# A change to a kernel

A Trainium2 kernel in Tile. Each change is traced through the code before it is run; then its result is given, and at the end why.

## The reference

~~~python
import jax, jax.numpy as jnp
from jax import lax
import numpy as np
D_MODEL = 1024
BATCH = 1
SEQ = 2048
DEPTH = 1
N_META = 16
ATT_HEADS = 16
HEAD_DIM = 64
ATT_WIDTH = ATT_HEADS * HEAD_DIM
POOL_WINDOWS = (2, 4, 8, 16)
POOL_GROUPS = len(POOL_WINDOWS)
POOL_WIDTH = D_MODEL
POOL_GROUP_WIDTH = POOL_WIDTH // POOL_GROUPS
MIX_WIDTH = ATT_WIDTH + POOL_WIDTH
Q_BLOCK = 128
LN_EPS = 1e-5
DEEPNORM_ALPHA = (2.0 * DEPTH) ** 0.25
DEEPNORM_BETA = (8.0 * DEPTH) ** -0.25
SPLITS = (ATT_WIDTH, 2 * ATT_WIDTH, 3 * ATT_WIDTH, 3 * ATT_WIDTH + ATT_HEADS,
          4 * ATT_WIDTH + ATT_HEADS, 4 * ATT_WIDTH + ATT_HEADS + POOL_WIDTH)
IN_COLS = 4 * ATT_WIDTH + ATT_HEADS + 2 * POOL_WIDTH
kernel_name = 'hybrid_fox_pool_deepnorm_layer'
def layer_norm(x, g, b):
    x32 = x.astype(jnp.float32)
    mu = jnp.mean(x32, axis=-1, keepdims=True)
    var = jnp.mean(jnp.square(x32 - mu), axis=-1, keepdims=True)
    y = (x32 - mu) * lax.rsqrt(var + LN_EPS) * g.astype(jnp.float32) + b.astype(jnp.float32)
    return y.astype(x.dtype)
def forgetting_attention(q, k, v, f_logit, b_forget):
    B, L, _ = q.shape
    q = q.reshape(B, L, ATT_HEADS, HEAD_DIM)
    k = k.reshape(B, L, ATT_HEADS, HEAD_DIM)
    v = v.reshape(B, L, ATT_HEADS, HEAD_DIM)
    log_f = jax.nn.log_sigmoid(f_logit.astype(jnp.float32) + b_forget.astype(jnp.float32))
    c = jnp.cumsum(log_f, axis=1)
    c_k = jnp.transpose(c, (0, 2, 1))
    key_pos = jnp.arange(L)
    scale = HEAD_DIM ** -0.5
    def attend(q_blk, c_blk, q_pos):
        s = jnp.einsum('bqhd,bkhd->bhqk', q_blk, k).astype(jnp.float32) * scale
        s = s + jnp.transpose(c_blk, (0, 2, 1))[..., :, None] - c_k[:, :, None, :]
        mask = key_pos[None, :] <= q_pos[:, None]
        s = jnp.where(mask[None, None], s, -jnp.inf)
        p = jax.nn.softmax(s, axis=-1).astype(v.dtype)
        return jnp.einsum('bhqk,bkhd->bqhd', p, v)
    o_meta = attend(q[:, :N_META], c[:, :N_META], jnp.arange(N_META))
    n_blk = (L - N_META) // Q_BLOCK
    q_blocks = jnp.moveaxis(q[:, N_META:].reshape(B, n_blk, Q_BLOCK, ATT_HEADS, HEAD_DIM), 1, 0)
    c_blocks = jnp.moveaxis(c[:, N_META:].reshape(B, n_blk, Q_BLOCK, ATT_HEADS), 1, 0)
    pos_blocks = (N_META + jnp.arange(n_blk * Q_BLOCK)).reshape(n_blk, Q_BLOCK)
    o_real = lax.map(lambda args: attend(*args), (q_blocks, c_blocks, pos_blocks))
    o_real = jnp.moveaxis(o_real, 0, 1).reshape(B, n_blk * Q_BLOCK, ATT_HEADS, HEAD_DIM)
    o = jnp.concatenate([o_meta, o_real], axis=1)
    return o.reshape(B, L, ATT_WIDTH)
def multiscale_pool(u, w_pool, pool_scale):
    B, L, _ = u.shape
    u32 = u.astype(jnp.float32)
    cs = jnp.pad(jnp.cumsum(u32, axis=1), ((0, 0), (1, 0), (0, 0)))
    t = jnp.arange(L)
    outs = []
    for gi, w in enumerate(POOL_WINDOWS):
        sl = slice(gi * POOL_GROUP_WIDTH, (gi + 1) * POOL_GROUP_WIDTH)
        csg = cs[:, :, sl]
        hi = csg[:, 1:]
        lo = jnp.pad(csg[:, :L + 1 - w], ((0, 0), (w - 1, 0), (0, 0)))
        cnt = jnp.minimum(t + 1, w).astype(jnp.float32)[None, :, None]
        outs.append((hi - lo) / cnt - u32[:, :, sl])
    d = jnp.stack(outs, axis=2)
    y = jnp.einsum('blgc,gce->blge', d, w_pool.astype(jnp.float32))
    y = y.reshape(B, L, POOL_WIDTH) * pool_scale.astype(jnp.float32)
    return y.astype(u.dtype)
def hybrid_layer(x, w_in, b_forget, w_pool, pool_scale, w_out, ln_g, ln_b):
    h = jnp.einsum('bld,dc->blc', x, w_in)
    q, k, v, f_logit, g_att, u, g_pool = jnp.split(h, SPLITS, axis=-1)
    a = forgetting_attention(q, k, v, f_logit, b_forget) * jax.nn.silu(g_att)
    p = multiscale_pool(u, w_pool, pool_scale) * jax.nn.silu(g_pool)
    y = jnp.einsum('blc,cd->bld', jnp.concatenate([a, p], axis=-1), w_out)
    return layer_norm(DEEPNORM_ALPHA * x + y, ln_g, ln_b)
def setup_inputs(seed: int = 0) -> dict:
    key = jax.random.key(seed)
    ks = jax.random.split(key, 13)
    f32 = jnp.float32
    x = jax.random.normal(ks[0], (BATCH, SEQ, D_MODEL), f32)
    meta_tokens = jax.random.normal(ks[1], (N_META, D_MODEL), f32)
    ln_in_g = 1.0 + 0.02 * jax.random.normal(ks[2], (D_MODEL,), f32)
    ln_in_b = 0.02 * jax.random.normal(ks[3], (D_MODEL,), f32)
    w_in = jax.random.normal(ks[4], (DEPTH, D_MODEL, IN_COLS), f32) * D_MODEL ** -0.5
    b_forget = (jnp.linspace(1.0, 6.0, ATT_HEADS, dtype=f32)[None, :]
                + 0.1 * jax.random.normal(ks[5], (DEPTH, ATT_HEADS), f32))
    w_pool = jax.random.normal(ks[6], (DEPTH, POOL_GROUPS, POOL_GROUP_WIDTH, POOL_GROUP_WIDTH), f32) * POOL_GROUP_WIDTH ** -0.5
    pool_scale = 1.0 + 0.1 * jax.random.normal(ks[7], (DEPTH, POOL_WIDTH), f32)
    w_out = jax.random.normal(ks[8], (DEPTH, MIX_WIDTH, D_MODEL), f32) * (MIX_WIDTH ** -0.5 * DEEPNORM_BETA)
    ln_g = 1.0 + 0.02 * jax.random.normal(ks[9], (DEPTH, D_MODEL), f32)
    ln_b = 0.02 * jax.random.normal(ks[10], (DEPTH, D_MODEL), f32)
    return {'x': x, 'meta_tokens': meta_tokens, 'ln_in_g': ln_in_g, 'ln_in_b': ln_in_b,
            'w_in': w_in, 'b_forget': b_forget, 'w_pool': w_pool, 'pool_scale': pool_scale,
            'w_out': w_out, 'ln_g': ln_g, 'ln_b': ln_b}
def reference(x, meta_tokens, ln_in_g, ln_in_b, w_in, b_forget, w_pool, pool_scale, w_out, ln_g, ln_b):
    B = x.shape[0]
    meta = jnp.broadcast_to(meta_tokens[None].astype(x.dtype), (B, N_META, D_MODEL))
    h = jnp.concatenate([meta, x], axis=1)
    h = layer_norm(h, ln_in_g, ln_in_b)
    for layer in range(DEPTH):
        h = hybrid_layer(h, w_in[layer], b_forget[layer], w_pool[layer], pool_scale[layer],
                         w_out[layer], ln_g[layer], ln_b[layer])
    return h[:, N_META:]
_drawn_inputs = setup_inputs
def setup_inputs(seed=0):
    import zlib
    import numpy as np
    out = dict(_drawn_inputs(seed))
    spreads = {}
    factors = {'meta_tokens': 8.0,
     'ln_in_g': 2.731,
     'ln_in_b': 2.931,
     'pool_scale': 3.182,
     'ln_g': 2.85,
     'ln_b': 2.921}
    for name, (base, spread) in spreads.items():
        noise = np.random.default_rng([zlib.crc32(name.encode()), seed]).standard_normal(out[name].shape)
        drawn = base * np.exp(spread * noise) if base else spread * noise
        out[name] = __import__('jax').numpy.asarray(drawn.astype(out[name].dtype))
    for name, factor in factors.items():
        out[name] = (out[name] * factor).astype(out[name].dtype)
    return out
~~~

## The kernel

This version passes the check below. Parts that the changes do not touch are left out, as marked.

~~~python
from collections import deque
from contextlib import ExitStack
import concourse.bass as bass
import concourse.tile as tile
from concourse import mybir
from concourse._compat import with_exitstack
from concourse.masks import make_identity
F32 = mybir.dt.float32
F32R = mybir.dt.float32r
BF16 = mybir.dt.bfloat16
AF = mybir.ActivationFunctionType
ALU = mybir.AluOpType
AX = mybir.AxisListType
P = 128
NM = 16
T = 2048
L = NM + T
D = 1024
KT = D // P
H = 16
DH = 64
NKT = 17
NEG = -1.0e30
EPS = 1e-5
ALPHA = 2.0 ** 0.25
WINDOWS = (2, 4, 8, 16)
CHUNKS = [(0, 416), (416, 828), (828, 1240), (1240, 1652), (1652, 2064)]
IN_ORDER = ("PE", "DVE", "Activation", "Pool")
DRAM = bass.MemoryType.DRAM
PSUM = bass.MemoryType.PSUM
def f32(ap):
    return ap.bitcast(F32)
# ... lines 33 to 53 left out
):
    nc = tc.nc
    last_on = {}
    def in_order(ins):
        raw = ins.ins
        e = str(raw.engine).split(".")[-1]
        if e in IN_ORDER:
            if e in last_on:
                tc.add_manual_dep(
                    raw, last_on[e].name,
                    mybir.DependencyInfo(mybir.DependencyClass.NoSync, mybir.DependencyReason.DATA),
                    reason="order",
                )
            last_on[e] = raw
        return ins
    class Ordered:
        def __init__(self, eng):
            self.eng = eng
        def __getattr__(self, name):
            f = getattr(self.eng, name)
            def call(*a, **k):
                return in_order(f(*a, **k))
            return call
# ... lines 77 to 85 left out
    def dma(out, in_):
        out, in_ = out[tuple(slice(None) for _ in out.shape)], in_[tuple(slice(None) for _ in in_.shape)]
        nc.sync.dma_start(
            out.bitcast(F32) if out.dtype == F32R else out, in_.bitcast(F32) if in_.dtype == F32R else in_
        )
    def mm3(ps, ah, al, bh, bl, first, last):
        mm(ps, ah, bh, start=first, stop=False)
        mm(ps, ah, bl, start=False, stop=False)
        mm(ps, al, bh, start=False, stop=last)
    def split(hi, lo, src, lo_eng=None):
        nc.scalar.copy(out=hi, in_=src)
        (lo_eng or nc.vector).tensor_tensor(out=lo, in0=src, in1=f32(hi), op=ALU.subtract)
    dram = ctx.enter_context(tc.tile_pool(name="dram", bufs=1, space=DRAM))
    def dtile(name, shape, dt):
        return dram.tile(shape, dt, tag=name, name=name)
# ... lines 101 to 118 left out
    def pool(stack, name, **k):
        if k.get("space") is not DRAM:
            k["reuse_waits"] = "tile"
        return stack.enter_context(tc.tile_pool(name=name, bufs=1, **k))
    cpool = pool(ctx, "cpool", side="right")
    ident = cpool.tile([P, P], F32, tag="ident", name="ident")
    make_identity(mk_ident, ident)
    identb = cpool.tile([P, P], BF16, tag="identb", name="identb")
    nc.vector.tensor_copy(identb, ident)
    mask_q = cpool.tile([P, P], BF16, tag="mask_q", name="mask_q")
# ... lines 129 to 133 left out
    mask_k = cpool.tile([P, P], BF16, tag="mask_k", name="mask_k")
# ... lines 135 to 139 left out
    mask_c = cpool.tile([P, NM], BF16, tag="mask_c", name="mask_c")
# ... lines 141 to 149 left out
    eps_t = cpool.tile([P, 1], F32, tag="eps_t", name="eps_t")
    nc.vector.memset(eps_t, EPS)
    bf_t = cpool.tile([H, 1], F32, tag="bf_t", name="bf_t")
    dma(bf_t, b_forget)
    psc_t = cpool.tile([P, 8], F32, tag="psc_t", name="psc_t")
    dma(psc_t, pool_scale)
    def bcast_row(dst, src):
        dma(dst, src[None, :].broadcast_to([P, D]))
    wfr = cpool.tile([P, KT, 48], F32R, tag="wfr", name="wfr")
# ... lines 159 to 161 left out
    hh = htp.tile([P, KT, L], F32R, tag="hh", name="hh")
    hl = htp.tile([P, KT, L], F32R, tag="hl", name="hl")
    psd = pool(phase_a, "psd", space=PSUM, side="right")
    def dense():
        return psd.tile([P, 512], F32, tag="d", name="d", bufs=2)
# ... lines 167 to 169 left out
    with ExitStack() as vscope:
# ... lines 171 to 173 left out
        def wslot(kind):
            if kind == "wst":
                return vpool.tile([P, 512], F32, tag="wst", name="wst", bufs=3)
            return vpool.tile([P, 512], F32R, tag=kind, name=kind, bufs=KT + 1)
        def vslot():
            return vpool.tile([P, 8 * P], F32R, tag="vs", name="vs", bufs=2)
        g_bc = lnp.tile([P, D], F32, tag="g_bc", name="g_bc")
        b_bc = lnp.tile([P, D], F32, tag="b_bc", name="b_bc")
        xts = {}
        def ln_load(i):
            n = NM if i < 0 else P
            xt = lnp.tile([P, D], F32, tag="xt", name="xt", bufs=4)
            dma(xt[:n], meta if i < 0 else x[P * i : P * (i + 1), :])
            xts[i] = xt
        def ln_norm(i):
            n = NM if i < 0 else P
            xt = xts[i]
            st = lnp.tile([P, 2, 6], F32, tag="bst", name="bst", bufs=2)
            for k in range(2):
                nc.vector.bn_stats(out=st[:n, k, :], in_=xt[:n, 512 * k : 512 * (k + 1)])
            mv = lnp.tile([P, 2], F32, tag="mv", name="mv", bufs=2)
            nc.vector.bn_aggr(out=mv[:n], in_=st[:n])
            rs = lnp.tile([P, 1], F32, tag="rs", name="rs", bufs=2)
            nc.scalar.activation(out=rs[:n], in_=mv[:n, 1:2], func=AF.Sqrt, bias=eps_t[:n])
            nc.vector.reciprocal(rs[:n], rs[:n])
            nb = lnp.tile([P, 1], F32, tag="nb", name="nb", bufs=2)
# ... lines 200 to 209 left out
        def ln_turn(i):
            n = NM if i < 0 else P
            xt = xts.pop(i)
            c0 = 0 if i < 0 else NM + P * i
            for q in range(2):
                tp = pst.tile([P, 4, P], F32, tag="tr", name="tr", bufs=2)
                for k in range(4):
                    nc.tensor.transpose(
                        tp[:, k, :n], xt[:n, P * (4 * q + k) : P * (4 * q + k + 1)], ident[:n, :n]
                    )
                dst = (slice(None), slice(4 * q, 4 * q + 4), slice(c0, c0 + n))
                split(hh[dst], hl[dst], tp[:, :, :n])
        def wv_load(half, kt):
            st = wslot("wst")
            dma(st, wv[half, kt])
            return st
        def wv_split(st):
            h_, l_ = wslot("wvh"), wslot("wvl")
            split(h_, l_, st)
            return h_, l_
# ... lines 230 to 242 left out
        def fuse_load(g, dh):
            us = []
            if dh == 0:
                us.append(wslot("wst"))
                dma(us[0].rearrange("p (k e) -> p k e", k=2), wpool[g])
            for k in range(2):
                us.append(wslot("wst"))
                dma(us[-1], wut[2 * g + k][:, 512 * dh : 512 * (dh + 1)])
            return us
        def fuse_split(us):
            r = []
            for u in us:
                h_, l_ = wslot("wvh"), wslot("wvl")
                split(h_, l_, u)
                r.append((h_, l_))
            return r
# ... lines 259 to 276 left out
        wfs = vpool.tile([P, KT, H], F32, tag="wfs", name="wfs")
# ... lines 278 to 334 left out
    def w_load(src):
        st = wq.tile([P, KT, P], F32, tag="wst", name="wst")
        dma(st, src)
        return st
    def w_slots():
        return [wq.tile([P, KT, P], F32R, tag=t, name=t, bufs=2) for t in ("wh", "wl")]
    def w_split(st):
        wh, wl = w_slots()
        split(wh, wl, st, nc.gpsimd)
        return wh, wl
    fp = pool(qscope, "fp")
    tri = fp.tile([P, 16, 8], F32, tag="tri", name="tri")
# ... lines 347 to 355 left out
    ones = fp.tile([P, 1], F32, tag="ones", name="ones")
    nc.vector.memset(ones, 1.0)
    for c0, c1 in CHUNKS:
# ... lines 359 to 363 left out
        zc = fp.tile([H, 416], F32, tag="zc", name="zc")
# ... lines 365 to 369 left out
    FW = L // 8
    zf = fp.tile([P, FW], F32, tag="zf", name="zf")
    dma(zf, fd.rearrange("h (s t) -> (h s) t", s=8))
    af = fp.tile([P, FW], F32, tag="af", name="af")
    uf = fp.tile([P, FW], F32, tag="uf", name="uf")
    lf = fp.tile([P, FW], F32, tag="lf", name="lf")
    off = fp.tile([P, 1], F32, tag="off", name="off")
# ... lines 377 to 396 left out
    def forget_end():
        tp = pst.tile([P, 4, P], F32, tag="tr", name="tr", bufs=2)
        mm(tp[:, 0, 0:1], tri.rearrange("p a b -> p (a b)"), zf[:, FW - 1 : FW], start=True, stop=True)
        nc.vector.tensor_copy(off, tp[:, 0, 0:1])
        nc.vector.tensor_scalar(
            out=zf, in0=zf, scalar1=off, scalar2=-1.0, op0=ALU.add, op1=ALU.mult
        )
        ch = fp.tile([P, FW], F32R, tag="af", name="ch")
        cl = fp.tile([P, FW], F32R, tag="uf", name="cl")
        split(ch, cl, zf)
        for t, d in ((0, ch), (1, cl)):
            dma(cd[t].rearrange("h (s t) -> (h s) t", s=8), d)
    ka = qp.tile([66, L], F32R, tag="ka", name="ka")
    qa = qp.tile([66, L], F32R, tag="qa", name="qa")
# ... lines 411 to 413 left out
    def tick():
        sched["steps"] -= 1
        if not pend:
            sched["credit"] = 0.0
            return
        sched["credit"] += max(0.3, len(pend) / max(sched["steps"], 1) if sched["tail"] else 0.0)
        while pend and sched["credit"] >= 1.0:
            sched["credit"] -= 1.0
            pend.popleft()()
    later = []
    def proj(w, c0, c1):
        ps = dense()
        for k in range(KT):
            mm3(
                ps[:, : c1 - c0], w[0][:, k], w[1][:, k], hh[:, k, c0:c1], hl[:, k, c0:c1],
                k == 0, k == KT - 1,
            )
            tick()
        if later:
            later.pop()()
        return ps[:, : c1 - c0]
    def max_piece(mx, i, p):
        lo, hi = max(112, 1024 * p), min(1024 * (p + 1), P * i + 256)
        base = 1024 * p
        def go():
            ps = psm.tile([P, 1024], F32, tag="mx", name="mx", bufs=2)
# ... lines 440 to 454 left out
    def max_end(h, mx):
        def go():
            nc.vector.tensor_tensor(
                out=mx[:, 0, 7:16], in0=mx[:, 0, 7:16], in1=mx[:, 1, 7:16], op=ALU.max
            )
            nc.vector.tensor_tensor(
                out=mx[:, 0, 15:16], in0=mx[:, 0, 15:16], in1=mx[:, 2, 15:16], op=ALU.max
            )
        def go2():
            tp = pst.tile([P, 4, P], F32, tag="tr", name="tr", bufs=2)
            nc.tensor.transpose(tp[:NM, 0, :], mx[:, 0, :], ident)
            mh = qp.tile([NM, P], F32R, tag="mh", name="mh")
            ml = qp.tile([NM, P], F32R, tag="ml", name="ml")
            nc.scalar.activation(out=mh, in_=tp[:NM, 0, :], func=AF.Copy, scale=-1.0)
            nc.vector.scalar_tensor_tensor(
                out=ml, in0=tp[:NM, 0, :], scalar=-1.0, in1=f32(mh),
                op0=ALU.mult, op1=ALU.subtract,
            )
            dma(md[h][0], mh)
            dma(md[h][1], ml)
        return [nothing, go, nothing, nothing, go2]
    def qk_job(h, w, mid):
        mx = qp.tile([P, 3, NM], F32, tag="mxs", name="mxs", bufs=2)
# ... lines 478 to 480 left out
        for ci, (c0, c1) in enumerate(CHUNKS):
# ... lines 482 to 487 left out
            lo = qp.tile([P, 416], F32R, tag="lo", name="lo", bufs=2)
# ... lines 489 to 510 left out
    def gp_job(c, w, mid):
        for j in range(4):
            ps = proj(w, NM + 512 * j, NM + 512 * (j + 1))
            if j == 0:
                sg = qp.tile([P, T], F32, tag="sg", name="sg")
            nc.scalar.activation(out=sg[:, 512 * j : 512 * (j + 1)], in_=ps, func=AF.Silu)
            if j == 1:
                mid()
        sg_cur[0] = sg
    def ga_job(c, w, mid):
        for j in range(4):
            ps = proj(w, NM + 512 * j, NM + 512 * (j + 1))
            st = wq.tile([P, 512], F32, tag="gst", name="gst", bufs=2)
            nc.scalar.activation(out=st, in_=ps, func=AF.Silu)
            dma(gd[c][:, 512 * j : 512 * (j + 1)], st)
            if j == 1:
                mid()
    def u_job(c, w, mid):
# ... lines 529 to 531 left out
        for ci, (c0, c1) in enumerate(CHUNKS):
            n = c1 - c0
            ps = proj(w, c0, c1)
            u = qp.tile([P, NM + 416], F32, tag="u", name="u", bufs=2)
# ... lines 536 to 539 left out
                nc.scalar.copy(out=u[:, 0:NM], in_=prev[:, prev_n : prev_n + NM])
            prev, prev_n = u, n
            s = u
            k = 1
            while k < win:
                first = first + k
                tag = "s" if 2 * k < win else "sl"
                nx = qp.tile([P, NM + 416], F32, tag=tag, name="s", bufs=2)
                nc.gpsimd.tensor_tensor(
                    out=nx[:, first : NM + n], in0=s[:, first : NM + n],
                    in1=s[:, first - k : NM + n - k], op=ALU.add,
                )
                s = nx
                k *= 2
            o0 = 2 * NM if c0 == 0 else NM
            t0 = c0 + o0 - NM - NM
            m = NM + n - o0
            def finish(s=s, u=u, n=n, o0=o0, t0=t0, m=m):
                nc.vector.scalar_tensor_tensor(
                    out=s[:, o0 : NM + n], in0=s[:, o0 : NM + n], scalar=1.0 / win,
                    in1=u[:, o0 : NM + n], op0=ALU.mult, op1=ALU.subtract,
                )
                nc.vector.scalar_tensor_tensor(
                    out=s[:, o0 : NM + n], in0=s[:, o0 : NM + n], scalar=psc_t[:, c : c + 1],
                    in1=sg[:, t0 : t0 + m], op0=ALU.mult, op1=ALU.mult,
                )
                ph = qp.tile([P, 416], F32R, tag="ph", name="ph", bufs=2)
                pl = qp.tile([P, 416], F32R, tag="pl", name="pl", bufs=2)
                split(ph[:, :m], pl[:, :m], s[:, o0 : NM + n], nc.gpsimd)
                dma(xmix["p", "h"][c, :, t0 : t0 + m], ph[:, :m])
                dma(xmix["p", "l"][c, :, t0 : t0 + m], pl[:, :m])
            later.append(finish)
            if ci == 1:
                mid()
    others = []
    for c in range(8):
        others.append((gp_job, c, wgp[c]))
        others.append((u_job, c, None))
    for c in range(8):
        others.append((ga_job, c, wga[c]))
    jobs = [others.pop(0), others.pop(0)]
    for h in range(H):
        jobs.append((qk_job, h, wqk[h]))
        while len(others) > 3 and 24 - len(others) < 2 + (h + 1) * 19 // 15:
            jobs.append(others.pop(0))
    jobs += others
    last_qk = max(n for n, j in enumerate(jobs) if j[0] is qk_job)
    sched["tail"] = False
    def fetch(n):
        if n < len(jobs) and jobs[n][2] is not None:
            return w_load(jobs[n][2])
        return None
    def ready(n, st):
        if st is not None:
            return w_split(st)
        w = w_slots()
        for t in range(2):
            dma(w[t], wupd[jobs[n][1]][t])
        return w
    cur = ready(0, fetch(0))
    state = {"st": fetch(1)}
    def nothing():
        pass
    pend.extend([nothing] * 3 + [forget_chain] + [nothing] * 5 + [forget_end])
    def run_jobs(n0, n1):
        for n in range(n0, n1):
            fn, a, _ = jobs[n]
            def mid():
                if n + 1 < len(jobs):
                    state["w"] = ready(n + 1, state["st"])
                    state["st"] = fetch(n + 2)
            w = state.get("w") or cur
            if fn is not qk_job:
                m = n
                steps = 0
                while m < len(jobs) and jobs[m][0] is not qk_job:
                    steps += 40 if jobs[m][0] is u_job else 32
                    m += 1
                sched["steps"] = steps + KT
                sched["tail"] = True
            fn(a, w, mid)
    run_jobs(0, last_qk + 2)
    while pend:
        pend.popleft()()
    qscope.close()
    scope_t.close()
    scope_m.close()
    phase_b = ExitStack()
    kvs = [pool(phase_b, "kv0"), None]
    pss = pool(phase_b, "pss", space=PSUM)
    kas, kbs, vts = [], [], []
    def kv_set(pl, s):
        ka = pl.tile([68, L], F32R, tag=f"ka{s}", name="ka")
        kb = pl.tile([P, L], F32R, tag=f"kb{s}", name="kb")
        vt = pl.tile([P, NKT - 1, P + 2], F32R, tag=f"vt{s}", name="vt")
        vc = pl.tile([P, 4, P + 2], F32R, tag=f"vc{s}", name="vc")
        nc.gpsimd.memset(f32(ka[0:2, :]), 1.0)
        nc.gpsimd.memset(f32(vc[96:P]), 0.0)
        for v in (vt, vc):
            nc.gpsimd.memset(f32(v[:, :, P : P + 2]), 1.0)
        kas.append(ka)
        kbs.append(kb)
        vts.append((vt, vc))
    kv_set(kvs[0], 0)
    zo = kvs[0].tile([P, DH + 2], F32R, tag="zo", name="zo")
    nc.vector.memset(f32(zo[:, 0:DH]), 0.0)
    nc.vector.memset(f32(zo[:, DH:]), 1.0)
    NQ = 3
    qas = []
    for s in range(NQ):
        qa = kvs[0].tile([68, 512], F32R, tag=f"qa{s}", name="qa")
        nc.vector.memset(f32(qa[0:4, :]), 1.0)
        qas.append(qa)
    loaded = {h: 0 for h in range(H)}
    def load_kv(h, i):
        ka, kb, (vt, vc) = kas[h % 2], kbs[h % 2], vts[h % 2]
        half, h8 = divmod(h, 8)
        if i == loaded[h]:
            loaded[h] += 1
            c0, c1 = 512 * i + (NM if i else 0), 512 * (i + 1) + NM
            dma(ka[2:4, c0:c1], cd[:, h, c0:c1])
            dma(ka[4:68, c0:c1], khd[h][:, c0:c1])
            dma(kb[0:DH, c0:c1], khd[h][:, c0:c1])
            dma(kb[DH:P, c0:c1], lod[h][DH:P, c0:c1])
            dma(vt[:, 4 * i : 4 * i + 4, 0:P], vd[half][h8, :, 4 * i : 4 * i + 4, :])
            dma(vc[P - NM : P, i, 0:P], vd[half][h8, :NM, 4 * i + 4, :])
    seqn = [(h, j) for h in range(H - 2) for j in range(4)]
    seqn += [(h, j) for j in range(3, -1, -1) for h in (H - 2, H - 1)]
    NB = len(seqn)
    qt = {}
    def load_q(n):
        h, j = seqn[n]
        qa = qas[n % NQ]
        qb = kvs[0].tile([P, 512], F32R, tag="qb", name="qb", bufs=NQ)
        sl = slice(NM + 512 * j, NM + 512 * (j + 1))
        dma(qa[0:2, :], md[h][:, 4 * j : 4 * j + 4, :].rearrange("a t q -> a (t q)"))
        dma(qa[4:68, :], qhd[h][:, sl])
        dma(qb[0:DH, :], lod[h][0:DH, sl])
        dma(qb[DH:P, :], qhd[h][:, sl])
        qt[n] = (qa, qb)
    last_use = {h: max(n for n, t in enumerate(seqn) if t[0] == h) for h in range(H)}
    first_use = {h: min(n for n, t in enumerate(seqn) if t[0] == h) for h in range(H)}
    kvq = deque()
    for n, (h, j) in enumerate(seqn):
        kvq.extend((h, i) for i in range(4) if i <= j and (h, i) not in kvq)
    fetched = [0]
    def prefetch(n, nv):
        k = 0
        while kvq:
            h, i = kvq[0]
            near = any(t[0] == h and t[1] >= i for t in seqn[n : n + 2])
            if h >= 2 and last_use[h - 2] >= nv or (k and not near) or first_use[h] > n + 5:
                break
            load_kv(h, i)
            kvq.popleft()
            k += 1
        while fetched[0] < min(NB, n + 3):
            load_q(fetched[0])
            fetched[0] += 1
    load_kv(0, 0)
    load_q(0)
    fetched[0] = 1
    kvq.popleft()
    run_jobs(last_qk + 2, len(jobs))
    phase_a.close()
    phase_w = ExitStack()
    bw = pool(phase_w, "bw", side="right")
    gt = pool(phase_w, "gt", side="right")
    psd1 = pool(phase_b, "psd1", space=PSUM)
    pso = pool(phase_b, "pso", space=PSUM)
    bp = pool(phase_b, "bp")
    kv_set(bp, 1)
    wsl = {}
    def wo_load(pl, half, n, k):
        st = pl.tile([P, 512], F32, tag="wst", name="wst", bufs=4)
        dma(st, wout[8 * half + k, :, 512 * n : 512 * (n + 1)])
        return st
    def wo_split(pl, half, n, k, st, eng=None):
        wh = pl.tile([P, 512], F32R, tag="wh", name="wh", bufs=KT)
        wl = pl.tile([P, 512], F32R, tag="wl", name="wl", bufs=KT)
        split(wh, wl, st, eng)
        wsl[half, n, k] = (wh, wl)
    def load_x(pl, half, tt, bufs=2):
        xs = []
        for part in "hl":
            t = pl.tile([P, 8, P], F32R, tag="x" + part, name="x" + part, bufs=bufs)
            dma(t, xmix[half, part][:, :, P * tt : P * (tt + 1)].rearrange("c p t -> p c t"))
            xs.append(t)
        return xs
    def wo_task(args):
        def a():
            st = wo_load(bw, *args)
            todo_late.append((state["round"] + 2, lambda: wo_split(bw, *args, st, nc.gpsimd)))
        return a
    wtasks = deque(wo_task((1, 0, k)) for k in range(KT))
    todo_late = deque()
    def out_tiles(half, n, tiles, base, scale, after_w):
        nxt = load_x(bw, "ap"[half], tiles[0])
        while (half, n, KT - 1) not in wsl:
            yield 0
        yield 0
        yield 0
        for i, tt in enumerate(tiles):
            xs = nxt
            if i + 1 < len(tiles):
                nxt = load_x(bw, "ap"[half], tiles[i + 1])
            ht = bw.tile([P, 512], F32, tag="ht", name="ht", bufs=2)
            sl = (slice(P * tt, P * (tt + 1)), slice(512 * n, 512 * (n + 1)))
            dma(ht, base[sl])
            ps = psd1.tile([P, 512], F32, tag="d", name="d", bufs=1)
            for k in range(KT):
                wh, wl = wsl[half, n, k]
                for t, (a, b) in enumerate(((0, wh), (0, wl), (1, wh))):
                    last = k == KT - 1 and t == 2
                    mm(ps, xs[a][:, k], b, start=k == 0 and t == 0, stop=last)
                    if t == 2 and i + 1 == len(tiles) and after_w:
                        wtasks.append(wo_task((*after_w, k)))
                    if not last:
                        yield 1
            yt = bw.tile([P, 512], F32, tag="yt", name="yt", bufs=2)
            nc.vector.scalar_tensor_tensor(
                out=yt, in0=ht, scalar=scale, in1=ps, op0=ALU.mult, op1=ALU.add
            )
            dma(yd[sl], yt)
            yield 2
    EARLY = [12, 13, 14, 15]
    order = [4 * j + i for j in range(2, -1, -1) for i in range(4)] + EARLY
    first_x = []
    def out_proj():
        yield from out_tiles(1, 0, range(16), hd, ALPHA, (1, 1))
        yield from out_tiles(1, 1, range(16), hd, ALPHA, (0, 0))
        while (KT - 1, 3) not in gated:
            yield 0
        yield from out_tiles(0, 0, EARLY, yd, 1.0, None)
        for tt in order[:2]:
            while (KT - 1, tt // 4) not in gated:
                yield 0
            first_x.append(load_x(bw, "a", tt))
    filler = out_proj()
    filled = [0]
    def fill(n, force=False):
        while n > 0:
            r = next(filler, None)
            if not r:
                return
            filled[0] += 1
            n -= 1
            if r == 2 and not force:
                return
    def units(j):
        full = [(kt, 0, 512) for kt in range(4 * j)]
        us = [full[a : a + 2] for a in range(0, 4 * j, 2)]
        us.append([(4 * j, 0, 512), (4 * j + 1, 112, 400)])
        us.append([(4 * j + 2, 240, 272), (4 * j + 3, 368, 144), (4 * j + 4, 496, 16)])
        return us
    araw = {}
    gated = set()
    post = []
    def after(d, fn):
        state["id"] = state.get("id", 0) + 1
        post.append((state["round"] + d, state["id"], fn))
    def chunk_end(p, j):
        sl = slice(512 * j, 512 * (j + 1))
        st = gt.tile([P, 8], F32, tag="st", name="st", bufs=2)
        dma(st, sd[p][:, sl].rearrange("a (b c) -> a b c", c=8))
        def s1():
            nc.vector.reciprocal(st, st)
            dma(rd[p][:, sl].rearrange("a (b c) -> a b c", c=8), st)
            rb = gt.tile([P, 512], F32, tag="rb", name="rb", bufs=2)
            for e in range(2):
                dma(rb[DH * e : DH * (e + 1), :], rd[p][e : e + 1, sl].broadcast_to([DH, 512]))
            sg = gt.tile([P, 512], F32, tag="sg", name="sg", bufs=2)
            dma(sg, gd[p][:, sl])
            def s2():
                a = araw.pop((p, j))
                for t in (rb, sg):
                    nc.gpsimd.tensor_tensor(out=a, in0=a, in1=t, op=ALU.mult)
                def s3():
                    ah = gt.tile([P, 512], F32R, tag="ah", name="ah", bufs=2)
                    al = gt.tile([P, 512], F32R, tag="al", name="al", bufs=2)
                    nc.vector.tensor_copy(out=ah, in_=a)
                    nc.gpsimd.tensor_tensor(out=al, in0=a, in1=f32(ah), op=ALU.subtract)
                    dma(xmix["a", "h"][p, :, sl], ah)
                    dma(xmix["a", "l"][p, :, sl], al)
                    gated.add((p, j))
                after(2, s3)
            after(4, s2)
        after(5, s1)
    seq = []
    for n, (h, j) in enumerate(seqn):
        us = units(j)
        for i, u in enumerate(us):
            seq.append((n, i, u, len(us)))
    units_state = {}
    units_tu = {}
    accs = {}
    def emit_s(m):
        n, i, u, nu = seq[m]
        h, j = seqn[n]
        qa, qb = qt[n]
        ka, kb = kas[h % 2], kbs[h % 2]
        ps = pss.tile([P, 1024], F32, tag="s", name="s", bufs=2)
        off = 0
        places = []
        for kt, q0, w in u:
            o = ps[:, off : off + w]
            ks = slice(P * kt, P * (kt + 1))
            if w == NM:
                ks = slice(P * kt - P + NM, P * kt + NM)
            diag = kt >= 4 * j
            places.append((kt, q0, w, off))
            off += w
            mm(o, ka[:, ks], qa[:, q0:512], start=True, stop=False)
            mm(o, kb[:, ks], qb[:, q0:512], start=False, stop=not diag)
            if diag:
                m0 = 16 if kt == 4 * j else 0
                mw = min(P, m0 + w) - m0
                mask = mask_c if w == NM else mask_k[:, m0 : m0 + mw]
                mm(o[:, 0:mw], identb, mask, start=False, stop=True)
        ph = bp.tile([P, 1024], F32R, tag="ph", name="ph", bufs=3)
        pl = bp.tile([P, 1024], F32R, tag="pl", name="pl", bufs=3)
        nc.scalar.activation(out=ph[:, :off], in_=ps[:, :off], func=AF.Exp)
        nc.scalar.activation(out=ps[:, :off], in_=ps[:, :off], func=AF.Exp)
        units_state[m] = (ph, pl, places)
        late_pl[m] = (ps, ph, pl, off)
        if i < 2 * j:
            if i == 0:
                accs[n] = bp.tile([P, 512], F32, tag="acc", name="acc", bufs=2)
                tu = accs[n]
            else:
                tu = bp.tile([P, 512], F32, tag="tu", name="tu", bufs=3)
            nc.gpsimd.tensor_tensor(
                out=tu, in0=f32(ph[:, 0:512]), in1=f32(ph[:, 512:1024]), op=ALU.add
            )
            units_tu[m] = tu
    def emit_pl(m):
        n, i, u, nu = seq[m]
        h, j = seqn[n]
        if 3 <= i <= 2 * j + 1:
            nc.vector.tensor_tensor(out=accs[n], in0=accs[n], in1=units_tu.pop(m - 2), op=ALU.add)
            if i == 2 * j + 1:
                th = bp.tile([P, 512], F32R, tag="th", name="th")
                tl = bp.tile([P, 512], F32R, tag="tl", name="tl")
                nc.vector.tensor_copy(out=th, in_=accs[n])
                nc.vector.tensor_tensor(out=tl, in0=accs[n], in1=f32(th), op=ALU.subtract)
                accs[n] = (th, tl)
        ps, ph, pl, off = late_pl.pop(m)
        nc.vector.tensor_tensor(
            out=pl[:, :off], in0=ps[:, :off], in1=f32(ph[:, :off]), op=ALU.subtract
        )
    late_pl = {}
    xy = {}
    def emit_pv(m):
        n, i, u, nu = seq[m]
        h, j = seqn[n]
        vt, vc = vts[h % 2]
        ph, pl, places = units_state.pop(m)
        if i == 0:
            xy[0] = pso.tile([P, 512], F32, tag="x", name="xo", bufs=2)
            xy[1] = pso.tile([P, 512], F32, tag="y", name="yo", bufs=1)
        xo, yo = xy[0], xy[1]
        last_u = i == nu - 1
        np_ = len(places)
        full = i < 2 * j
        for idx, (kt, q0, w, off) in enumerate(places):
            first = i == 0 and idx == 0
            sl = slice(off, off + w)
            rows, v = (slice(96, P), vc[:, j]) if w == NM else (slice(0, P), vt[:, kt])
            mm(
                xo[:, q0:512], v[rows, 0:P], ph[rows, sl],
                start=first, stop=last_u and idx == np_ - 1,
            )
            if not full:
                mm(yo[0 : DH + 2, q0:512], zo[rows], ph[rows, sl], start=first, stop=False)
        if last_u and j:
            for t in accs.pop(n):
                mm(yo[0 : DH + 2, :], zo, t, start=False, stop=False)
        for idx, (kt, q0, w, off) in enumerate(places):
            rows, v = (slice(96, P), vc[:, j]) if w == NM else (slice(0, P), vt[:, kt])
            mm(
                yo[0 : DH + 2, q0:512], v[rows, DH:], pl[rows, off : off + w],
                start=full and i == 0 and idx == 0, stop=last_u and idx == np_ - 1,
            )
        if last_u:
            c1 = bp.tile([65, 512], F32, tag="c1", name="c1", bufs=2)
            nc.scalar.copy(out=c1, in_=yo[0:65, :])
            t = bp.tile([DH, 512], F32, tag="t", name="t", bufs=2)
            nc.vector.tensor_tensor(out=t, in0=xo[DH:P, :], in1=c1[0:DH, :], op=ALU.add)
            p, e = divmod(h, 2)
            if e == 0:
                araw[p, j] = gt.tile([P, 512], F32, tag="araw", name="araw", bufs=6)
            sl = slice(512 * j, 512 * (j + 1))
            nc.vector.tensor_tensor(
                out=araw[p, j][DH * e : DH * (e + 1), :], in0=xo[0:DH, :], in1=t, op=ALU.add
            )
            dma(sd[p][e : e + 1, sl], c1[64:65, :])
            if e == 1:
                after(1, lambda: chunk_end(p, j))
    total_fill = 2 * 16 * KT * 3
    nseq = len(seq)
    def service():
        state["round"] += 1
        r = state["round"]
        while todo_late and todo_late[0][0] <= r:
            todo_late.popleft()[1]()
        if wtasks:
            wtasks.popleft()()
        due = sorted(t for t in post if t[0] <= r)
        for t in due:
            post.remove(t)
            t[2]()
    state["round"] = 0
    state["fill"] = 0.0
    def weight(m):
        n, i, u, nu = seq[m] if m < nseq else seq[-1]
        return 2.0 if i < nu - 2 else 1.0
    LEAD, TAIL = 12, 24
    for m in range(nseq + 2):
        if m < nseq:
            emit_s(m)
        if m >= LEAD:
            if m < nseq - TAIL:
                w = [weight(t) for t in range(m, nseq - TAIL)]
                state["fill"] += (total_fill - filled[0]) * w[0] / sum(w)
            else:
                state["fill"] = 8.0
            k = min(int(state["fill"]), 8)
            state["fill"] = min(state["fill"] - k, 4.0)
            fill(k)
        if m < nseq:
            emit_pl(m)
        if m > 1:
            emit_pv(m - 2)
        if 0 < m < nseq:
            prefetch(seq[m][0], seq[m - 1][0])
        service()
    fill(2 * total_fill, True)
    phase_b.close()
    phase_c = ExitStack()
    psc = pool(phase_c, "psc", space=PSUM)
    cp = pool(phase_c, "cp")
    g_bc = cp.tile([P, D], F32, tag="g_bc", name="g_bc")
    b_bc = cp.tile([P, D], F32, tag="b_bc", name="b_bc")
    def c_load(tt):
        xs = first_x.pop(0) if first_x else load_x(cp, "a", tt, 5)
        yt = cp.tile([P, D], F32, tag="yt", name="yt", bufs=6)
        dma(yt, yd[P * tt : P * (tt + 1), :])
        st = cp.tile([P, 2, 6], F32, tag="bst", name="bst", bufs=6)
        return xs, yt, st
    def c_half(tt, xs, yt, st, n):
        nsl = slice(512 * n, 512 * (n + 1))
        if n or tt not in EARLY:
            ps = psc.tile([P, 512], F32, tag="d", name="d", bufs=4)
            for k in range(KT):
                wh, wl = wsl[0, n, k]
                mm3(ps, xs[0][:, k], xs[1][:, k], wh, wl, k == 0, k == KT - 1)
            nc.vector.tensor_tensor(out=yt[:, nsl], in0=ps, in1=yt[:, nsl], op=ALU.add)
        nc.vector.bn_stats(out=st[:, n, :], in_=yt[:, nsl])
    AHEAD = 3
    WAHEAD = 4
    tiles = [c_load(order[i]) for i in range(2)]
    sts = [wo_load(bw, 0, 1, k) for k in range(WAHEAD)]
    tiles += [c_load(order[i]) for i in range(2, AHEAD + 1)]
    for i in range(AHEAD):
        c_half(order[i], *tiles[i], 0)
        for k in range(KT * i // AHEAD, KT * (i + 1) // AHEAD):
            wo_split(cp, 0, 1, k, sts[k])
            if k + WAHEAD < KT:
                sts.append(wo_load(bw, 0, 1, k + WAHEAD))
            service()
    while post:
        service()
    bcast_row(g_bc, ln_g)
    bcast_row(b_bc, ln_b)
    for i, tt in enumerate(order):
        if i + AHEAD < 16:
            c_half(order[i + AHEAD], *tiles[i + AHEAD], 0)
        if i + AHEAD + 1 < 16:
            tiles.append(c_load(order[i + AHEAD + 1]))
        xs, yt, st = tiles[i]
        c_half(tt, xs, yt, st, 1)
        mv = cp.tile([P, 2], F32, tag="mv", name="mv", bufs=2)
        nc.vector.bn_aggr(out=mv, in_=st)
        rs = cp.tile([P, 1], F32, tag="rs", name="rs", bufs=2)
        nc.scalar.activation(out=rs, in_=mv[:, 1:2], func=AF.Sqrt, bias=eps_t)
        nc.vector.reciprocal(rs, rs)
        nc.vector.tensor_scalar(
            out=yt, in0=yt, scalar1=mv[:, 0:1], scalar2=rs, op0=ALU.subtract, op1=ALU.mult
        )
        last = i >= 14
        for q in range(2 if last else 1):
            qs = slice(512 * q, 512 * (q + 1)) if last else slice(0, D)
            eng = nc.vector if last else nc.gpsimd
            eng.tensor_tensor(out=yt[:, qs], in0=yt[:, qs], in1=g_bc[:, qs], op=ALU.mult)
            eng.tensor_tensor(out=yt[:, qs], in0=yt[:, qs], in1=b_bc[:, qs], op=ALU.add)
            dma(out[P * tt : P * (tt + 1), qs], yt[:, qs])
    phase_c.close()
    phase_w.close()
def _layout(inputs):
    import numpy as np
    a = {k: np.asarray(v) for k, v in inputs.items()}
    w = a["w_in"][0]
    def cols(lo, n):
        return w[:, lo : lo + n]
    def col_tiles(m):
        return m.reshape(KT, P, 8, P).transpose(2, 1, 0, 3)
    q = cols(0, D).reshape(KT, P, H, 1, DH)
    k = cols(D, D).reshape(KT, P, H, 1, DH)
    qk = np.concatenate([q, k], axis=3).transpose(2, 1, 0, 3, 4).reshape(H, P, KT, P)
    g0 = 3 * D + H
    arrays = {
        "x": a["x"].reshape(T, D),
        "meta": a["meta_tokens"],
        "ln_in_g": a["ln_in_g"],
        "ln_in_b": a["ln_in_b"],
        "wqk": qk,
        "wv": cols(2 * D, D).reshape(KT, P, 2, 512).transpose(2, 0, 1, 3),
        "wf": cols(3 * D, H).reshape(KT, P, H).transpose(1, 0, 2),
        "wga": col_tiles(cols(g0, D)),
        "wgp": col_tiles(cols(g0 + 2 * D, D)),
        "wut": cols(g0 + D, D).T.reshape(KT, P, D),
        "wpool": a["w_pool"][0].reshape(4, 2, P, 256).transpose(0, 2, 1, 3),
        "wout": a["w_out"][0].reshape(16, P, D),
        "b_forget": a["b_forget"].reshape(H, 1),
        "pool_scale": a["pool_scale"].reshape(8, P).T,
        "ln_g": a["ln_g"].reshape(D),
        "ln_b": a["ln_b"].reshape(D),
    }
    return {k: np.ascontiguousarray(v) for k, v in arrays.items()}
def kernel(**inputs):
    import concourse.bacc as _bacc
    import concourse.tile as _tile
    from concourse import mybir as _mybir
    from concourse.bass_utils import run_bass_kernel_spmd as _run
    nc = _bacc.Bacc("TRN2", target_bir_lowering=False, num_devices=1)
    arrays, args = {}, []
    for name, arr in _layout(inputs).items():
        arrays[f"in_{name}_dram"] = arr
        args.append(
            nc.dram_tensor(
                f"in_{name}_dram", arr.shape, _mybir.dt.from_np(arr.dtype), kind="ExternalInput"
            ).ap()
        )
    args.append(nc.dram_tensor("out_0_dram", (T, D), F32, kind="ExternalOutput").ap())
    with _tile.TileContext(nc) as tc:
        kernel_body(tc, *args)
    r = _run(nc, [arrays], core_ids=[0])
    return r.results[0]["out_0_dram"].reshape(1, T, D)
~~~

## The check

Each version is built for the chip and then run in the instruction-level simulator with its race detector on. The run must end, and the outputs must be finite and agree with the reference within bounds. A version can fail by a data race, a semaphore race, a deadlock, NaN or inf, wrong values, a read of memory that it has not written, or a refusal by the build. The simulator fills memory that was never written with NaN and refuses most reads of bytes that still belong to an earlier tile. Tile gives a tile its slot at its first write; tiles of one tag take their slots in the order in which the code first writes them, while other ready work may be reordered; a deadlock over slots is found when the kernel is built.

## Change 1, to the kernel above

~~~diff
--- before.py
+++ after.py
@@ -737,8 +737,8 @@
         nxt = load_x(bw, "ap"[half], tiles[0])
         while (half, n, KT - 1) not in wsl:
             yield 0
-        yield 0
-        yield 0
+        for _ in range(3):
+            yield 0
         for i, tt in enumerate(tiles):
             xs = nxt
             if i + 1 < len(tiles):
@@ -999,7 +999,7 @@
     WAHEAD = 4
     tiles = [c_load(order[i]) for i in range(2)]
     sts = [wo_load(bw, 0, 1, k) for k in range(WAHEAD)]
-    tiles += [c_load(order[i]) for i in range(2, AHEAD + 1)]
+    tiles += [c_load(order[i]) for i in range(2, AHEAD + 2)]
     for i in range(AHEAD):
         c_half(order[i], *tiles[i], 0)
         for k in range(KT * i // AHEAD, KT * (i + 1) // AHEAD):
@@ -1014,10 +1014,10 @@
     for i, tt in enumerate(order):
         if i + AHEAD < 16:
             c_half(order[i + AHEAD], *tiles[i + AHEAD], 0)
-        if i + AHEAD + 1 < 16:
-            tiles.append(c_load(order[i + AHEAD + 1]))
         xs, yt, st = tiles[i]
         c_half(tt, xs, yt, st, 1)
+        if i + AHEAD + 2 < 16:
+            tiles.append(c_load(order[i + AHEAD + 2]))
         mv = cp.tile([P, 2], F32, tag="mv", name="mv", bufs=2)
         nc.vector.bn_aggr(out=mv, in_=st)
         rs = cp.tile([P, 1], F32, tag="rs", name="rs", bufs=2)
~~~

### Trace

1. The diff, by hunk.
   - `out_tiles`: two `yield 0` become three after the weight wait. This moves when `fill` issues matmuls into tag `d` of `psd1`.
   - Pre-loop: `range(2, AHEAD + 1)` becomes `range(2, AHEAD + 2)`, so with AHEAD = 3 `order[4]` is also loaded before the first `c_half`. It touches tags `xh`/`xl` (5 slots), `yt` (6) and `bst` (6), and reads `xmix["a", ...]` and `yd`.
   - Main loop: the load moves below `c_half(tt, xs, yt, st, 1)` and takes index `i + AHEAD + 2`.

2. Does the third `yield 0` leave the filler unfinished? `fill` returns on `if not r`, even with `force`, so a pending zero at the end would matter. Each of the 4 EARLY tiles yields 23 ones and a 2, giving 24 units, 96 in all. The wait is on `(7, 3)`. The units per chunk are 2, 4, 6, 8 for j = 0..3.

3. Gate times follow from `seqn`, which ends (14,3),(15,3),(14,2),(15,2),(14,1),(15,1),(14,0),(15,0). After (15,3) come 12+8+4 = 24 units, so its last unit is nseq-25. `emit_pv(m - 2)` runs it at m = nseq-23, where round equals m. The delays 1+5+4+2 = 12 put s3 at round nseq-11, which is the service of iteration nseq-12.

4. `fill` at nseq-11 then passes that gate. With three zeros (weights present) it spends nseq-11, nseq-10 and nseq-9. Units start at nseq-8, and ten iterations of 8 through nseq+1 give 80. The forced call has 16 left and does not stop on 2. The later zeros depend on `(7, 2)`, computed next. The two `out_tiles` calls for half 1 lose one round each; the quota is recomputed from `filled[0]`, and thirteen tail rounds before nseq-11 add slack.

5. Chunk (7,2): the last unit of (15,2) is nseq-1-12 = nseq-13, its pv is at nseq-11, and s3 is at nseq+1. The loop `for m in range(nseq + 2)` ends with round nseq+2, so `(7, 2)` is gated. The forced fill finishes and fills `first_x` twice. Hunk 1 closes on those numbers.

6. Slots in the new loop. First trip, i = 0: tiles 0..4 are held, `c_half(order[3], 0)` and `c_half(order[0], 1)` run, then tile 5 is loaded. `yt` holds 0..5, six slots of six. In `x`, tiles 0 and 1 come from `bw`, so `cp` holds 2..5, four of five.
   - i = 2: tile 7 takes the sixth `xh` in `cp` and needs tile 2's slot, whose last reader, `c_half(.., 1)`, is already written above the load. `yt` 7 reuses `yt` 1, whose output DMA is earlier in the code.
   - i = 10: tile 15 is the last load. At i = 11 the guard 16 < 16 stops it.
   - `c_half(order[i + 3], 0)` finds its tile: at i = 2 it wants tile 5, loaded at i = 0.
   No slot cycle forms, and pool sizes are unchanged.

7. Does the early load of `order[4]` read finished data? `order` is 8, 9, 10, 11, 4, 5, ..., so `order[4]` is token tile 4, columns 512 to 639, chunk j = 1. `load_x` reads `xmix["a", part][:, :, P * tt : P * (tt + 1)]` for all eight c, including c = 7. The only printed writer of `xmix["a", ...]` is s3: `dma(xmix["a", "h"][p, :, sl], ah)`.

8. Chunk (7,1): four units follow (15,1), so its last unit is nseq-5 and its pv is at m = nseq-3. `chunk_end` runs at round nseq-2, s1 is due at nseq+3, s2 at nseq+7, s3 at nseq+9. The attention loop ends at nseq+2. Phase C's next `service()` calls sit inside `for i in range(AHEAD)`, below `tiles += [...]`. At the `order[4]` load, even s1 has not been traced.

9. Before the change, `order[3]` = 11 (chunk 2, gated at nseq+1) was the last pre-load. `order[4]` came after `while post: service()`. Now the read precedes its write in the code. Tile's tracking goes by traced accesses, so it can only order the later write behind this read. That makes no race, but the DMA reads `xmix["a", "h"][7, :, 512:640]` and the matching `l` bytes never written. `yd` for that tile, both halves, is already written by `out_tiles`.

10. Tiles 5 and onward load in the main loop, after `while post` has drained, so they are safe. The fault is therefore the single early load of token tile 4. It is certain on every schedule. The unwritten bytes, NaN in the simulator, would then enter `c_half(order[4], ...)` matmuls and output rows 512 to 639. NaN in the output is the consequence; the read of unwritten DRAM is met first. The forecast is failure by that read.

Verdict before the run: it reads memory that it has not written, or goes out of bounds (chance of passing: 3 in 100).

### Result

The version produced NaN or inf.

~~~text
NonfiniteError: xah_133 has 16384 nan elements, 12.5%
~~~

## Trying a fix

Steps 7 to 9 found this fault. `xah_133` is likely `xmix["a", "h"]`; 16384 is the 128 × 128 block of c = 7, 12.5% of the 8 × 128 × 128 elements `order[4]` reads. A repair can load that tile after `while post` has drained.

~~~diff
--- before.py
+++ after.py
@@ -1000,5 +1000,5 @@
     tiles = [c_load(order[i]) for i in range(2)]
     sts = [wo_load(bw, 0, 1, k) for k in range(WAHEAD)]
-    tiles += [c_load(order[i]) for i in range(2, AHEAD + 2)]
+    tiles += [c_load(order[i]) for i in range(2, AHEAD + 1)]
     for i in range(AHEAD):
         c_half(order[i], *tiles[i], 0)
@@ -1010,4 +1010,5 @@
     while post:
         service()
+    tiles.append(c_load(order[AHEAD + 1]))
     bcast_row(g_bc, ln_g)
     bcast_row(b_bc, ln_b)
~~~

The drain traces every s3 before the read of token tile 4, so its block for c = 7 is written and the DMA is ordered behind the write. `tiles` again holds 0 to 4 when the main loop starts, so its indices and `AHEAD + 2` load fit. At most five `cp` slots of `xh` and six of `yt` are held. The remaining risk is an ordering fault in the moved load or the third `yield 0`, both found sound by count. Chance of passing: 93 in 100.

The patched version passed the check.

The pass confirms that the load below `while post` cures the fault. It gives up only the overlap of `order[4]`'s load with the `AHEAD` loop; the deeper main-loop load stays. By count, a place between that loop and `while post` would also serve, since its eight `service()` calls reach nseq+10. That `xah_133` is `xmix["a", "h"]` rests on left-out lines. The third `yield 0` was not tested alone, and the patched version was not run on a chip.

## Why change 1 failed

A read of DRAM must be traced after the write it needs, because the order between two accesses follows the order in which they are traced, not the place of their lines in the text. The simulator's NaN fill makes a breach visible where the bytes read were never written. Before the change, `range(2, AHEAD + 1)` protected these lines by ending at `order[3]`. By the code, a chip would read whatever those bytes held, and output rows 512 to 639 would be wrong unless they happened to be right (not run).

The trace in hindsight. Steps 7 to 9 decided it: the delays of `after` put s3 past the end of the attention loop. Step 9 foresaw a read of unwritten bytes and step 10 put NaN second; the check reported that same read by its NaN content, not as a refused access. The filler and slot counts of steps 2 to 6 agree with the pass but were not tested one by one, and the third `yield 0` remains in the patched version. The verdict assumed that no left-out line writes `xmix["a", ...]`, and the NaN share agrees with that.

To carry over. When a prefetch from DRAM is made one tile deeper or moved across a loop that runs deferred stores, compute the round in which the last write to any part of that slice is traced and check that it comes before the load is traced.
